# A change to a kernel

A Trainium2 kernel in Tile. Each change is traced through the code before it is run; then its result is given, and at the end why.

## The inputs

From the reference program:

~~~python
D_MODEL = 2048
BATCH = 1
SEQ = 256
DEPTH = 1
CHUNK = 64
PLE_DIM = 256
D_CONV = D_MODEL
CONV_WIDTH = 3
RET_HEADS = 8
RET_DK = D_MODEL // RET_HEADS
RET_DV = 2 * RET_DK
RET_QK = RET_HEADS * RET_DK
RET_V = RET_HEADS * RET_DV
D_FF = -(-8 * D_MODEL // (3 * 256)) * 256
ROPE_BASE = 10000.0
EPS = 1e-6
SPLITS = (D_CONV, D_CONV, D_CONV, RET_QK, RET_QK, RET_V, RET_V, D_MODEL, D_MODEL)
N_IN = sum(SPLITS)
kernel_name = "hybrid_shortconv_retention_block"
_first_inputs = setup_inputs
_narrow_inputs = setup_inputs
_drawn_inputs = setup_inputs
def setup_inputs(seed: int = 0) -> dict:
    key = jax.random.key(seed)
    ks = jax.random.split(key, 18)
    f32 = jnp.float32
    def w(k, shape, fan_in):
        return jax.random.normal(k, shape, f32) * (fan_in ** -0.5)
    def gain(k, shape):
        return 1.0 + 0.01 * jax.random.normal(k, shape, f32)
    return {
        "x": jax.random.normal(ks[0], (BATCH, SEQ, D_MODEL), f32),
        "p": jax.random.normal(ks[1], (DEPTH, BATCH, SEQ, PLE_DIM), f32),
        "g_mix": gain(ks[2], (DEPTH, D_MODEL)),
        "w_in": w(ks[3], (DEPTH, D_MODEL, N_IN), D_MODEL),
        "conv_w": w(ks[4], (DEPTH, CONV_WIDTH, D_CONV), CONV_WIDTH),
        "w_conv_out": w(ks[5], (DEPTH, D_CONV, D_MODEL), D_CONV),
        "g_ret": gain(ks[6], (DEPTH, RET_V)),
        "w_ret_out": w(ks[7], (DEPTH, RET_V, D_MODEL), RET_V),
        "w_o": w(ks[8], (DEPTH, D_MODEL, D_MODEL), D_MODEL),
        "g_ffn": gain(ks[9], (DEPTH, D_MODEL)),
        "w_ffn_in": w(ks[10], (DEPTH, D_MODEL, 2 * D_FF), D_MODEL),
        "w_ffn_out": w(ks[11], (DEPTH, D_FF, D_MODEL), D_FF),
        "g_ple": gain(ks[12], (DEPTH, D_MODEL)),
        "w_ple_gate": w(ks[13], (DEPTH, D_MODEL, D_MODEL), D_MODEL),
        "w_ple_proj": w(ks[14], (DEPTH, PLE_DIM, D_MODEL), PLE_DIM),
        "g_final": gain(ks[15], (D_MODEL,)),
    }
def setup_inputs(seed=0):
    import zlib
    import numpy as np
    out = dict(_first_inputs(seed))
    spreads = {}
    factors = {}
    for name, (base, spread) in spreads.items():
        noise = np.random.default_rng([zlib.crc32(name.encode()), seed]).standard_normal(out[name].shape)
        drawn = base * np.exp(spread * noise) if base else spread * noise
        out[name] = __import__('jax').numpy.asarray(drawn.astype(out[name].dtype))
    for name, factor in factors.items():
        out[name] = (out[name] * factor).astype(out[name].dtype)
    return out
def setup_inputs(seed=0):
    out = dict(_narrow_inputs(seed))
    wider = {'g_mix': 6.05, 'g_ret': 12.0, 'g_ffn': 10.32, 'g_ple': 12.0, 'g_final': 6.19}
    for name, times in wider.items():
        mean = out[name].mean()
        out[name] = (mean + times * (out[name] - mean)).astype(out[name].dtype)
    return out
def setup_inputs(seed=0):
    import zlib
    import numpy as np
    out = dict(_drawn_inputs(seed))
    spreads = {}
    factors = {'g_ple': 3.283}
    for name, (base, spread) in spreads.items():
        noise = np.random.default_rng([zlib.crc32(name.encode()), seed]).standard_normal(out[name].shape)
        drawn = base * np.exp(spread * noise) if base else spread * noise
        out[name] = __import__('jax').numpy.asarray(drawn.astype(out[name].dtype))
    for name, factor in factors.items():
        out[name] = (out[name] * factor).astype(out[name].dtype)
    return out
~~~

## The kernel

This version passes the check below. Parts that the changes do not touch are left out, as marked.

~~~python
from contextlib import ExitStack
from functools import partial
import numpy as np
import concourse.bass as bass
import concourse.tile as tile
from concourse import mybir
from concourse._compat import with_exitstack
from concourse.masks import make_identity
F32 = mybir.dt.float32
F32R = mybir.dt.float32r
AF = mybir.ActivationFunctionType
ALU = mybir.AluOpType
P = 128
D = 2048
S = 256
NT = S // P
PLE = 256
HEADS = 8
DK = 256
DV = 512
CHUNK = 64
D_FF = 5632
EPS = 1e-6
ROPE_BASE = 10000.0
W = 512
KG = 4
NBLK = 30
FAST3 = (False, True, False, True, False, True, False, False)
FAST2 = (False, True, False, True, False, False, False, False)
FAST4 = (False, True, False, True, True, False, True, False)
C_B, C_C, C_V = 0, D, 2 * D
C_Q, C_K = 3 * D, 4 * D
C_RV = 5 * D
C_RG = C_RV + HEADS * DV
C_GC = C_RG + HEADS * DV
C_GR = C_GC + D
G_MIX, G_FFN, G_PLE, G_CONV, G_RET = 0, 16, 32, 48, 96
def shape_constants():
    f32 = np.float32
    half = DK // 2
    inv = np.power(f32(ROPE_BASE), -np.arange(half, dtype=f32) / f32(half)).astype(f32)
    ang = np.arange(S, dtype=f32)[:, None] * inv[None, :]
    rope = np.stack([np.cos(ang), np.sin(ang)], axis=1).astype(f32)
    gamma = 1.0 - 2.0 ** (-5.0 - np.arange(HEADS))
    n, m = np.arange(S)[None, :], np.arange(S)[:, None]
    decay = np.power(gamma[:, None, None], np.abs(n - m)[None].astype(np.float64))
    decay = decay * (m // CHUNK <= n // CHUNK)[None] * DK**-0.5
    masks = np.concatenate([decay[:, :P, :P], decay[:, :P, :]], axis=2).astype(f32)
    return np.ascontiguousarray(rope), np.ascontiguousarray(masks)
# ... lines 50 to 72 left out
):
    nc = tc.nc
    PSUM = bass.MemoryType.PSUM
    const = ctx.enter_context(tc.tile_pool(name="const", bufs=1))
    small = ctx.enter_context(tc.tile_pool(name="small", bufs=2))
    blk_pool = ctx.enter_context(tc.tile_pool(name="blk", bufs=NBLK))
    diff_pool = ctx.enter_context(tc.tile_pool(name="diff", bufs=4))
    raw_pool = ctx.enter_context(tc.tile_pool(name="raw", bufs=3))
    part_pool = ctx.enter_context(tc.tile_pool(name="part", bufs=6))
    ps_pool = ctx.enter_context(tc.tile_pool(name="ps", bufs=8, space=PSUM))
    dram_pool = ctx.enter_context(tc.tile_pool(name="dram", bufs=1, space=bass.MemoryType.DRAM))
    x_v = x[0].rearrange("(t p) n -> p t n", p=P)
    out_v = out[0].rearrange("(t p) n -> p t n", p=P)
    def blk(shape, dtype, name):
        return blk_pool.tile(shape, dtype, tag="blk", name=name)
    def aux(name):
        return ps_pool.tile([P, 2, S], F32, tag="ps", name=name)
    def bank(name):
        return ps_pool.tile([P, W], F32, tag="ps", name=name)
    waiting = []
    def later(groups, fn):
        waiting.append([groups, fn])
    def group_done():
        for item in waiting:
            item[0] -= 1
        while waiting and min(item[0] for item in waiting) <= 0:
            i = next(i for i, item in enumerate(waiting) if item[0] <= 0)
            waiting.pop(i)[1]()
    gains = const.tile([P, P], F32, name="gains")
    gains_in = small.tile([P, P], F32, name="gains_in", bufs=1)
    mix_in = small.tile([G_FFN, P], F32, name="mix_in", bufs=1)
    nc.sync.dma_start(out=mix_in, in_=g_mix[0].rearrange("(c p) -> c p", p=P))
    ident = const.tile([P, P], F32, name="ident")
    make_identity(nc, ident)
    minus_half = const.tile([P, NT], F32, name="minus_half")
    nc.vector.memset(minus_half, -0.5)
    warm = small.tile([P, NT], F32, name="warm", bufs=1)
    nc.scalar.activation(out=warm, in_=minus_half, func=AF.Sigmoid)
    warm_ps = aux("warm_ps")
    for i in range(16):
        nc.tensor.transpose(out=warm_ps[:, 0, :P], in_=ident, identity=ident)
    def transposed(src, j0, name):
        pt = aux(name)
        for t in range(NT):
            for j in range(2):
                nc.tensor.transpose(
                    out=pt[:, j, t * P : (t + 1) * P],
                    in_=src[:, t, (j0 + j) * P : (j0 + j + 1) * P],
                    identity=ident,
                )
        return pt
    def transposed_split(src, name, gain=None, wide=W, forms=None, tiles=None):
        nk = wide // P
        hi = blk([P, nk, S], F32R, f"{name}_hi")
        lo = blk([P, nk, S], F32R, f"{name}_lo")
        for j0 in range(0, nk, 2):
            pt = transposed(src, j0, f"{name}_t{j0}")
            a = form_source(f"{name}_{j0}") if forms is not None and any(forms[1][len(forms[0]) :]) else None
            if gain is None:
                nc.scalar.copy(out=hi[:, j0 : j0 + 2, :], in_=pt)
                nc.vector.tensor_tensor(
                    out=lo[:, j0 : j0 + 2, :], in0=pt, in1=hi[:, j0 : j0 + 2, :].bitcast(F32), op=ALU.subtract
                )
            else:
                for j in range(2):
                    g = gains[:, gain + j0 + j : gain + j0 + j + 1]
                    nc.scalar.activation(out=hi[:, j0 + j, :], in_=pt[:, j, :], func=AF.Copy, scale=g)
                    nc.vector.scalar_tensor_tensor(
                        out=lo[:, j0 + j, :],
                        in0=pt[:, j, :],
                        scalar=g,
                        in1=hi[:, j0 + j, :].bitcast(F32),
                        op0=ALU.mult,
                        op1=ALU.subtract,
                    )
                    if a is not None:
                        nc.scalar.activation(out=a[:, j, :], in_=pt[:, j, :], func=AF.Copy, scale=g)
            if forms is not None:
                further_forms(a, *forms, f"{name}_{j0}")
        turned = [(hi[:, j, :], lo[:, j, :]) for j in range(nk)]
        if tiles is not None:
            tiles.append((hi, lo))
        return turned
    t1, t2 = slice(0, P), slice(P, 2 * P)
    def further_forms(a, forms, fast, name):
        i = len(forms)
        if not any(fast[i:]):
            forms.append(None)
            return
        stt = nc.vector.scalar_tensor_tensor
        tt = nc.vector.tensor_tensor
        n = 4 if fast[i] else 2
        mix = small.tile([P, 4, P], F32, tag="form_m", name=f"{name}_m", bufs=1)[:, :n, :]
        if fast[i]:
            a11, a12, a21, a22 = a[:, 0, t1], a[:, 1, t1], a[:, 0, t2], a[:, 1, t2]
            stt(out=mix[:, 0, :], in0=a21, scalar=-1.0, in1=a22, op0=ALU.mult, op1=ALU.subtract)
            stt(out=mix[:, 1, :], in0=mix[:, 0, :], scalar=-1.0, in1=a11, op0=ALU.mult, op1=ALU.subtract)
            tt(out=mix[:, 2, :], in0=a11, in1=a21, op=ALU.subtract)
            tt(out=mix[:, 3, :], in0=a12, in1=mix[:, 1, :], op=ALU.subtract)
            more = blk([P, 2, 4, P], F32R, f"{name}_s")
        else:
            tt(out=mix, in0=a[:, :, t1], in1=a[:, :, t2], op=ALU.subtract)
            more = diff_pool.tile([P, 2, 2, P], F32R, tag="diff", name=f"{name}_d")
        nc.scalar.copy(out=more[:, 0], in_=mix)
        tt(out=more[:, 1], in0=mix, in1=more[:, 0].bitcast(F32), op=ALU.subtract)
        forms.append([(more[:, 0, k, :], more[:, 1, k, :]) for k in range(n)])
    def form_source(name):
        return small.tile([P, 2, S], F32, tag="form_a", name=f"{name}_a", bufs=1)
    def thrice(ps, stat, mov, first, last):
        (xh, xl), (wh, wl) = stat, mov
        nc.tensor.matmul(out=ps, lhsT=xh, rhs=wh, start=first, stop=False)
        nc.tensor.matmul(out=ps, lhsT=xh, rhs=wl, start=False, stop=False)
        nc.tensor.matmul(out=ps, lhsT=xl, rhs=wh, start=False, stop=last)
    def plain_group(lhs, w, k0, c1, c2, name):
        ps = [[bank(f"{name}_ps{c}{t}") for t in range(NT)] for c in range(2)]
        n = D // P
        for k in range(0, n, 2):
            ws = halves(load_pair(w, k0 + k, c1, c2, f"{name}_{k}"), f"{name}_{k}")
            for j in range(2):
                xh, xl = lhs[k0 + k + j]
                for c in range(2):
                    for t, ts in enumerate((t1, t2)):
                        thrice(ps[c][t], (xh[:, ts], xl[:, ts]), ws[2 * c + j], k == j == 0, k + j == n - 1)
            group_done()
        return ps
    def product_group(lhs, forms, fast, w, c1, c2, name):
        last_fast = max(i for i, f in enumerate(fast) if f)
        left = {p: 0 for p in range(1, 9)}
        for i, f in enumerate(fast):
            for p in (1, 2, 3, 4, 5, 6, 7) if f else (2, 4, 3, 5) if i < last_fast else (2, 4, 3, 8):
                left[p] += 1 if f else 2
        total, banks = dict(left), {}
        def add(p, stat, mov):
            if p not in banks:
                banks[p] = bank(f"{name}_p{p}")
            thrice(banks[p], stat, mov, left[p] == total[p], left[p] == 1)
            left[p] -= 1
        tt = nc.vector.tensor_tensor
        ca = blk([P, NT, W], F32, f"{name}_ca")
        cb = blk([P, NT, W], F32, f"{name}_cb")
        for i, f in enumerate(fast):
            rows = w[2 * i * P : 2 * (i + 1) * P, :].rearrange("(c p) n -> p c n", p=P)
            raw = raw_pool.tile([P, 4, W], F32, tag="raw", name=f"{name}_raw{i}")
            nc.sync.dma_start(out=raw[:, 1:3, :], in_=rows[:, :, c1 : c1 + W])
            nc.sync.dma_start(out=raw[:, 0:4:3, :], in_=rows[:, :, c2 : c2 + W])
            blocks = lhs[2 * i : 2 * i + 2]
            (a11, a21), (a12, a22) = ([(h[:, t], l[:, t]) for t in (t1, t2)] for h, l in blocks)
            if f:
                b11, b21, b22 = halves(raw[:, 1:4, :], f"{name}_b{i}")
                hi, lo = (part_pool.tile([P, 4, W], F32R, tag="part", name=f"{name}_t{i}_{x}") for x in ("hi", "lo"))
                tt(out=raw[:, 1, :], in0=raw[:, 1, :], in1=raw[:, 0, :], op=ALU.subtract)
                tt(out=raw[:, 0, :], in0=raw[:, 3, :], in1=raw[:, 0, :], op=ALU.subtract)
                nc.scalar.copy(out=hi[:, 0:2, :], in_=raw[:, 0:2, :])
                tt(out=raw[:, 3, :], in0=raw[:, 3, :], in1=raw[:, 1, :], op=ALU.add)
                tt(out=raw[:, 2, :], in0=raw[:, 2, :], in1=raw[:, 3, :], op=ALU.subtract)
                nc.scalar.copy(out=hi[:, 2:4, :], in_=raw[:, 2:4, :])
                for js in (slice(0, 2), slice(2, 4)):
                    tt(out=lo[:, js, :], in0=raw[:, js, :], in1=hi[:, js, :].bitcast(F32), op=ALU.subtract)
                t3, tt1, t4, tt2 = ((hi[:, j, :], lo[:, j, :]) for j in range(4))
                s1, s2, s3, s4 = forms[i]
                for p, stat, mov in (
                    (1, a11, b11),
# ... lines 235 to 240 left out
                ):
                    add(p, stat, mov)
            else:
                b12, b11, b21, b22 = halves(raw, f"{name}_b{i}")
                for j, (x1, x2, b1, b2) in enumerate(((a11, a21, b11, b12), (a12, a22, b21, b22))):
                    add(2, x1, b1)
                    add(4, x2, b1)
                    if i < last_fast:
                        add(5, x2, b2)
                        add(3, forms[i][j], b2)
                    else:
                        add(3, x1, b2)
                        add(8, x2, b2)
            if i == last_fast:
                nc.scalar.copy(out=ca[:, 0, :], in_=banks[1])
                tt(out=cb[:, 0, :], in0=banks[6], in1=ca[:, 0, :], op=ALU.add)
                tt(out=ca[:, 1, :], in0=banks[7], in1=cb[:, 0, :], op=ALU.add)
                tt(out=cb[:, 1, :], in0=banks[5], in1=ca[:, 1, :], op=ALU.add)
                tt(out=cb[:, 0, :], in0=banks[5], in1=cb[:, 0, :], op=ALU.add)
            if i < len(fast) - 1:
                group_done()
        for p, c, t in ((2, ca, 0), (4, ca, 1), (3, cb, 0), (8, cb, 1)):
            if p in banks:
                tt(out=c[:, t, :], in0=banks[p], in1=c[:, t, :], op=ALU.add)
        group_done()
        return ca, cb
    def load(pieces, k0, kn, name, step=KG):
        raw = raw_pool.tile([P, KG, W], F32, tag="raw", name=f"{name}_raw")
        for j in range(0, kn, step):
            at, jn = 0, min(step, kn - j)
            for w, c0, cn in pieces:
                nc.sync.dma_start(
                    out=raw[:, j : j + jn, at : at + cn],
                    in_=w[(k0 + j) * P : (k0 + j + jn) * P, c0 : c0 + cn].rearrange("(c p) n -> p c n", p=P),
                )
                at += cn
        return raw
    def load_pair(w, k, c1, c2, name):
        raw = raw_pool.tile([P, 4, W], F32, tag="raw", name=f"{name}_raw")
        rows = w[k * P : (k + 2) * P, :].rearrange("(c p) n -> p c n", p=P)
        nc.sync.dma_start(out=raw[:, 0:2, :], in_=rows[:, :, c1 : c1 + W])
        nc.sync.dma_start(out=raw[:, 2:4, :], in_=rows[:, :, c2 : c2 + W])
        return raw
    last_copy = [None]
    def halves(src, name):
        n = src.shape[1]
        hi, lo = (part_pool.tile([P, 4, W], F32R, tag="part", name=f"{name}_{x}") for x in ("hi", "lo"))
        last_copy[0] = nc.scalar.copy(out=hi[:, :n, :], in_=src)
        nc.vector.tensor_tensor(out=lo[:, :n, :], in0=src, in1=hi[:, :n, :].bitcast(F32), op=ALU.subtract)
        return [(hi[:, j, :], lo[:, j, :]) for j in range(n)]
    def split(raw, kn, name, pool=None):
        if pool is None:
            return halves(raw[:, :kn, :], name)
        parts = []
        for h0 in range(0, kn, 2):
            hi, lo = (pool.tile([P, 2, W], F32R, tag="blk", name=f"{name}_{x}{h0}") for x in ("hi", "lo"))
            last_copy[0] = nc.scalar.copy(out=hi, in_=raw[:, h0 : h0 + 2, :])
            nc.vector.tensor_tensor(out=lo, in0=raw[:, h0 : h0 + 2, :], in1=hi.bitcast(F32), op=ALU.subtract)
            parts += [(hi[:, j, :], lo[:, j, :]) for j in range(2)]
        return parts
    def products(ps, left, right, t, first, last):
        (xh, xl), (wh, wl) = left, right
        ts = slice(t * P, (t + 1) * P)
        nc.tensor.matmul(out=ps, lhsT=xh[:, ts], rhs=wh, start=first, stop=False)
        nc.tensor.matmul(out=ps, lhsT=xh[:, ts], rhs=wl, start=False, stop=False)
        nc.tensor.matmul(out=ps, lhsT=xl[:, ts], rhs=wh, start=False, stop=last)
    def project(lhs, nk, pieces, name, loaded=None, before=None):
        ps = [bank(f"{name}_ps{t}") for t in range(NT)]
        for k0 in range(0, nk, KG):
            if before is not None:
                before(k0)
            kn = min(KG, nk - k0)
            if loaded is None:
                parts = split(load(pieces, k0, kn, name), kn, name)
            else:
                parts = sum((halves(raw, name) for raw in loaded[k0 // KG]), [])
            for j in range(kn):
                for t in range(NT):
                    products(ps[t], lhs[k0 + j], parts[j], t, k0 + j == 0, k0 + j == nk - 1)
            group_done()
        return ps
    def rsqrt(r, var, scale, name, bias=EPS):
        n = r.shape[1]
        v, h, y, e = (
            small.tile([P, NT], F32, tag=f"{name}_{x}", name=f"{name}_{x}")[:, :n] for x in ("v", "h", "y", "e")
# ... lines 326 to 335 left out
    class RowScale:
        def __init__(self, name, chunks=D // W):
            self.name = name
            self.parts = const.tile([P, NT, chunks], F32, name=f"{name}_parts")
            self.r = const.tile([P, NT], F32, name=f"{name}_r")
        def add(self, src, n, tiles=range(NT)):
            for t in tiles:
                junk = small.tile([P, W], F32, tag="junk", name="junk", bufs=1)
                nc.scalar.activation(
                    out=junk[:, : src.shape[2]],
                    in_=src[:, t, :],
                    func=AF.Square,
                    accum_out=self.parts[:, t, n : n + 1],
                )
        def done(self):
            s = small.tile([P, NT], F32, tag="ssum", name="ssum")
            nc.vector.reduce_sum(s, self.parts, axis=mybir.AxisListType.X)
            rsqrt(self.r, s, 1.0 / D, "rms")
            return [self.r[:, t : t + 1] for t in range(NT)]
        def so_far(self, t, n):
            s = small.tile([P, 1], F32, tag="part", name="part")
            nc.vector.reduce_sum(s, self.parts[:, t, :n], axis=mybir.AxisListType.X)
            nc.vector.tensor_scalar(out=s, in0=s, scalar1=1.0 / D, scalar2=EPS, op0=ALU.mult, op1=ALU.add)
            return s
        def done_with(self, t, n, s):
            rsqrt(self.r[:, t : t + 1], self.parts[:, t, n : n + 1], 1.0 / D, "rms", bias=s)
            return self.r[:, t : t + 1]
    hT, hT_tiles = [], []
    rows1 = RowScale("r1")
    x_in, loaded = [], []
    for n in range(D // W):
        t = blk([P, NT, W], F32, f"x_in{n}")
        step = W // 2 if n == 0 else W
        for c in range(n * W, (n + 1) * W, step):
            nc.sync.dma_start(out=t[:, :, c - n * W : c - n * W + step], in_=x_v[:, :, c : c + step])
        x_in.append(t)
        loaded.append([])
        for k in range(n * KG, (n + 1) * KG, 2):
            raw = blk([P, 2, W], F32, f"g0_raw{k}")
            rows = w_in[0][k * P : (k + 2) * P, C_RG : C_RG + W]
            nc.sync.dma_start(out=raw, in_=rows.rearrange("(c p) n -> p c n", p=P))
            loaded[n].append(raw)
    mix_ps = aux("mix_ps")
    nc.tensor.transpose(out=mix_ps[:, 0, :G_FFN], in_=mix_in, identity=ident[:G_FFN, :G_FFN])
    nc.vector.tensor_copy(gains[:, :G_FFN], mix_ps[:, 0, :G_FFN])
    def ready_x(k0):
        n = k0 // KG
        hT.extend(transposed_split(x_in[n], f"hT{n}", G_MIX + 4 * n, tiles=hT_tiles))
    first = project(hT, D // P, [], "g0", loaded=loaded, before=ready_x)
    with tc.issue_after(last_copy[0].ins):
        for n in range(D // W):
            rows1.add(x_in[n], n)
    r1 = rows1.done()
    for row, src in (
        (G_FFN, g_ffn),
        (G_PLE, g_ple),
        (G_CONV, conv_w.rearrange("a t d -> a (t d)")),
        (G_RET, g_ret),
    ):
        n = src.shape[1] // P
        nc.sync.dma_start(out=gains_in[row : row + n, :], in_=src[0].rearrange("(c p) -> c p", p=P))
    nc.vector.memset(gains_in[:G_FFN, :], 0.0)
    rope_sb = const.tile([P, NT, 2, DK // 2], F32, name="rope_sb")
    nc.sync.dma_start(out=rope_sb, in_=rope.rearrange("(t p) a f -> p t a f", p=P))
    def ready_gains():
        gains_ps = aux("gains_ps")
        nc.tensor.transpose(out=gains_ps[:, 0, :P], in_=gains_in, identity=ident)
        nc.vector.tensor_copy(gains[:, G_FFN:], gains_ps[:, 0, G_FFN:P])
    later(3, ready_gains)
    yrT = []
    def scores(h, qkT, mask):
        sc = aux(f"sc{h}")
        for i, m in enumerate((1, 0)):
            ms = slice(m * P, (m + 1) * P)
            for d in range(2):
                (qh, ql), (kh, kl) = qkT[d], qkT[2 + d]
                for n, (kk, qq) in enumerate(((kh, qh), (kh, ql), (kl, qh))):
                    nc.tensor.matmul(
                        out=sc[:, i, :], lhsT=kk[:, ms], rhs=qq, start=d == n == 0, stop=d == 1 and n == 2
                    )
        pr = small.tile([P, 3 * P], F32, tag="pr", name=f"pr{h}", bufs=1)
        ph = small.tile([P, 3 * P], F32R, tag="ph", name=f"ph{h}", bufs=1)
        pl = small.tile([P, 3 * P], F32R, tag="pl", name=f"pl{h}", bufs=1)
        nc.vector.tensor_tensor(
            out=pr, in0=sc.rearrange("p a n -> p (a n)")[:, P:], in1=mask, op=ALU.mult
        )
        nc.scalar.copy(out=ph, in_=pr)
        nc.vector.tensor_tensor(out=pl, in0=pr, in1=ph.bitcast(F32), op=ALU.subtract)
        return ph, pl
    def mix_values(h, ph, pl, vh, vl, on):
        o_ps = []
        stats = small.tile([P, NT, 2], F32, tag="stats", name=f"stats{h}")
        for t, blocks in enumerate((((1, 0),), ((2, 0), (0, 1)))):
# ... lines 429 to 439 left out
            bn = small.tile([P, 6], F32, tag="bn", name="bn")
# ... lines 441 to 443 left out
        rstd = small.tile([P, NT], F32, tag="rstd", name=f"rstd{h}")
        rsqrt(rstd, stats[:, :, 1], 1.0, "gn")
        shift = small.tile([P, NT], F32, tag="shift", name=f"shift{h}")
# ... lines 447 to 453 left out
    def turn_qk(h, qk, qkT):
        qkT.extend(transposed_split(qk, f"qkT{h}"))
    def attend(h, qkT, mask, vh, vl, on, sg):
        ph, pl = scores(h, qkT, mask)
        later(1, partial(mix, h, ph, pl, vh, vl, on, sg))
    def mix(h, ph, pl, vh, vl, on, sg):
        mix_values(h, ph, pl, vh, vl, on)
        if sg is not None:
            gated(h, on, sg)
    def gated(h, on, sg):
        nc.vector.tensor_tensor(out=on, in0=on, in1=sg, op=ALU.mult)
        later(1, partial(turn_y, h, on))
    def turn_y(h, on):
        yrT.extend(transposed_split(on, f"yrT{h}", G_RET + 4 * h))
    def gate(h, ps=None):
        if ps is None:
            ps = project(hT, D // P, [(w_in[0], C_RG + h * DV, DV)], f"g{h}")
        sg = blk([P, NT, W], F32, f"sg{h}")
        for t in range(NT):
            nc.scalar.activation(out=sg[:, t, :], in_=ps[t], func=AF.Sigmoid, scale=r1[t])
            nc.vector.scalar_tensor_tensor(
                out=sg[:, t, :], in0=ps[t], scalar=r1[t], in1=sg[:, t, :], op0=ALU.mult, op1=ALU.mult
            )
        return sg
    hF = []
    def make_hF():
        for n in range(D // W):
            hi, lo = hT_tiles[n]
            for j0 in (0, 2):
                a = form_source(f"hF{n}_{j0}")
                if any(FAST3[len(hF) :]):
                    js = slice(j0, j0 + 2)
                    nc.vector.tensor_tensor(
                        out=a, in0=hi[:, js, :].bitcast(F32), in1=lo[:, js, :].bitcast(F32), op=ALU.add
                    )
                further_forms(a, hF, FAST3, f"hF{n}_{j0}")
    def rope(h, ps):
        qk = blk([P, NT, W], F32, f"qk{h}")
        for t in range(NT):
            ab = blk([P, 2, 4, P], F32, f"ab{h}_{t}")
            for which in range(2):
                nc.vector.scalar_tensor_tensor(
                    out=ab[:, which],
                    in0=ps[t].rearrange("p (g f) -> p g f", f=P),
                    scalar=r1[t],
                    in1=rope_sb[:, t, which, :].unsqueeze(1).broadcast_to([P, 4, P]),
                    op0=ALU.mult,
                    op1=ALU.mult,
                )
            o4 = qk[:, t, :].rearrange("p (g e f) -> p g e f", e=2, f=P)
            a4 = ab[:, 0].rearrange("p (g e) f -> p g e f", e=2)
            b4 = ab[:, 1].rearrange("p (g e) f -> p g e f", e=2)
            nc.vector.tensor_tensor(
                out=o4[:, :, 0, :], in0=a4[:, :, 0, :], in1=b4[:, :, 1, :], op=ALU.subtract
            )
            nc.vector.tensor_tensor(out=o4[:, :, 1, :], in0=a4[:, :, 1, :], in1=b4[:, :, 0, :], op=ALU.add)
        return qk
    def attend_early(h, qkT, mask, probs):
        probs.extend(scores(h, qkT, mask))
    def mix_late(h, probs, vh, vl, on, sg):
        mix(h, *probs, vh, vl, on, sg)
    def head(h):
        mask = small.tile([P, 3 * P], F32, tag="mask", name=f"mask{h}")
        nc.sync.dma_start(out=mask, in_=masks[h])
        ps = project(hT, D // P, [(w_in[0], C_Q + h * DK, DK), (w_in[0], C_K + h * DK, DK)], f"qk{h}")
        qkT, probs = [], []
        later(2, partial(turn_qk, h, rope(h, ps), qkT))
        later(5, partial(attend_early, h, qkT, mask, probs))
        g, v = product_group(hT, hF, FAST2, w_in[0], C_RG + h * DV, C_RV + h * DV, f"gv{h}")
        sig = blk([P, NT, W], F32, f"sig{h}")
        vh = blk([P, NT, W], F32R, f"vh{h}")
        vl = blk([P, NT, W], F32R, f"vl{h}")
        for t in range(NT):
            nc.scalar.activation(out=vh[:, t, :], in_=v[:, t, :], func=AF.Copy, scale=r1[t])
            nc.vector.scalar_tensor_tensor(
                out=vl[:, t, :],
                in0=v[:, t, :],
                scalar=r1[t],
                in1=vh[:, t, :].bitcast(F32),
                op0=ALU.mult,
                op1=ALU.subtract,
            )
        for t in range(NT):
            nc.scalar.activation(out=sig[:, t, :], in_=g[:, t, :], func=AF.Sigmoid, scale=r1[t])
            nc.vector.scalar_tensor_tensor(
                out=g[:, t, :], in0=g[:, t, :], scalar=r1[t], in1=sig[:, t, :], op0=ALU.mult, op1=ALU.mult
            )
        on = blk([P, NT, W], F32, f"on{h}")
        later(1, partial(mix_late, h, probs, vh, vl, on, g))
    def first_head(h, ps):
        mask = small.tile([P, 3 * P], F32, tag="mask", name=f"mask{h}")
        nc.sync.dma_start(out=mask, in_=masks[h])
        sg = gate(h, ps)
        later(2, make_hF)
        ps = project(hT, D // P, [(w_in[0], C_Q + h * DK, DK), (w_in[0], C_K + h * DK, DK)], f"qk{h}")
        qk = rope(h, ps)
        qkT = []
        later(2, partial(turn_qk, h, qk, qkT))
        ps = project(hT, D // P, [(w_in[0], C_RV + h * DV, DV)], f"v{h}")
        vh = blk([P, NT, W], F32R, f"vh{h}")
        vl = blk([P, NT, W], F32R, f"vl{h}")
        for t in range(NT):
            nc.scalar.activation(out=vh[:, t, :], in_=ps[t], func=AF.Copy, scale=r1[t])
            nc.vector.scalar_tensor_tensor(
                out=vl[:, t, :],
                in0=ps[t],
                scalar=r1[t],
                in1=vh[:, t, :].bitcast(F32),
                op0=ALU.mult,
                op1=ALU.subtract,
            )
        on = blk([P, NT, W], F32, f"on{h}")
        later(1, partial(attend, h, qkT, mask, vh, vl, on, sg))
    acc = [dram_pool.tile([P, NT, W], F32, name=f"acc{n}") for n in range(D // W)]
    def ret_out(half):
        n0 = half * D // P
        for n in range(0, D // W, 2):
            ps = plain_group(yrT, w_ret_out[0], n0, n * W, (n + 1) * W, f"ro{half}_{n}")
            for c in (n, n + 1):
                part = blk([P, NT, W], F32, f"acc{half}_{c}")
                if half == 1:
                    nc.sync.dma_start(out=part, in_=acc[c])
                for t in range(NT):
                    if half == 0:
                        nc.scalar.copy(out=part[:, t, :], in_=ps[c - n][t])
                    else:
                        nc.vector.tensor_tensor(out=part[:, t, :], in0=ps[c - n][t], in1=part[:, t, :], op=ALU.add)
                nc.sync.dma_start(out=acc[c], in_=part)
    first_head(0, first)
    for h in range(1, HEADS // 2):
        head(h)
    head(4)
    ret_out(0)
    for h in range(5, HEADS):
        head(h)
    ycT = []
    def conv_u(n, u, uT, y):
        nc.vector.memset(uT[:, :, 0:2], 0.0)
        for j0 in (0, 2):
            pt = transposed(u, j0, f"uT{n}_{j0}")
            nc.scalar.copy(out=uT[:, j0 : j0 + 2, 2:], in_=pt)
        for j in range(4):
            c = G_CONV + 4 * n + j
            nc.scalar.activation(out=y[:, j, :], in_=uT[:, j, 0:S], func=AF.Copy, scale=gains[:, c : c + 1])
            for tap in (1, 2):
                c += 16
                nc.vector.scalar_tensor_tensor(
                    out=y[:, j, :],
                    in0=uT[:, j, tap : tap + S],
                    scalar=gains[:, c : c + 1],
                    in1=y[:, j, :],
                    op0=ALU.mult,
                    op1=ALU.add,
                )
    def conv_gate(n, cb, y):
        yh = blk([P, 4, S], F32R, f"ych{n}")
        yl = blk([P, 4, S], F32R, f"ycl{n}")
        for j0 in (0, 2):
            js = slice(j0, j0 + 2)
            pt = transposed(cb, j0, f"bT{n}_{j0}")
            nc.vector.tensor_tensor(out=y[:, js, :], in0=pt, in1=y[:, js, :], op=ALU.mult)
            nc.scalar.copy(out=yh[:, js, :], in_=y[:, js, :])
            nc.vector.tensor_tensor(
                out=yl[:, js, :], in0=y[:, js, :], in1=yh[:, js, :].bitcast(F32), op=ALU.subtract
            )
        ycT.extend((yh[:, j, :], yl[:, j, :]) for j in range(4))
    ys = {}
    def conv_cv(n):
        c, v = product_group(hT, hF, FAST2, w_in[0], C_C + n * W, C_V + n * W, f"cv{n}")
        for t in range(NT):
            nc.scalar.activation(out=c[:, t, :], in_=c[:, t, :], func=AF.Copy, scale=r1[t])
            nc.vector.scalar_tensor_tensor(
                out=v[:, t, :], in0=v[:, t, :], scalar=r1[t], in1=c[:, t, :], op0=ALU.mult, op1=ALU.mult
            )
        uT = small.tile([P, 4, S + 2], F32, tag="uT", name=f"uT{n}", bufs=1)
        ys[n] = blk([P, 4, S], F32, f"y{n}")
        later(2, partial(conv_u, n, v, uT, ys[n]))
    def conv_b(n):
        bs = product_group(hT, hF, FAST2, w_in[0], C_B + n * W, C_B + (n + 1) * W, f"cb{n}")
        for i, b in enumerate(bs):
            for t in range(NT):
                nc.scalar.activation(out=b[:, t, :], in_=b[:, t, :], func=AF.Copy, scale=r1[t])
            later(2 + i, partial(conv_gate, n + i, b, ys[n + i]))
    ps = plain_group(hT, w_in[0], 0, C_B, C_B + W, "cb0")
    first_b = [blk([P, NT, W], F32, f"cb0_{i}") for i in range(2)]
    for i, b in enumerate(first_b):
        for t in range(NT):
            nc.scalar.activation(out=b[:, t, :], in_=ps[i][t], func=AF.Copy, scale=r1[t])
    ret_out(1)
    for n in range(2):
        conv_cv(n)
        later(5, partial(conv_gate, n, first_b[n], ys[n]))
    conv_cv(2)
    conv_cv(3)
    conv_b(2)
    gates, mT = [], []
    def turn_m(n, m):
        mT.extend(transposed_split(m, f"mT{n}"))
    for n in range(D // W):
        gc, gr = product_group(hT, hF, FAST3, w_in[0], C_GC + n * W, C_GR + n * W, f"gate{n}")
        for g in (gc, gr):
            for t in range(NT):
                nc.scalar.activation(out=g[:, t, :], in_=g[:, t, :], func=AF.Sigmoid, scale=r1[t])
        ret = blk([P, NT, W], F32, f"ret{n}")
        nc.sync.dma_start(out=ret, in_=acc[n])
        nc.vector.tensor_tensor(out=gr, in0=gr, in1=ret, op=ALU.mult)
        gates.append((gc, gr))
    for n in range(0, D // W, 2):
        ps = plain_group(ycT, w_conv_out[0], 0, n * W, (n + 1) * W, f"co{n}")
# ... lines 663 to 668 left out
    x1, h2T, h2F = [], [], []
    rows2 = RowScale("r2")
    def turn_x(n, xn, rows, gain, turned, name, forms=None):
        turned.extend(transposed_split(xn, f"{name}{n}", gain + 4 * n, forms=forms))
        rows.add(xn, n)
    for n in range(0, D // W, 2):
        ps = plain_group(mT, w_o[0], 0, n * W, (n + 1) * W, f"wo{n}")
        for i in range(2):
            xn = blk([P, NT, W], F32, f"x1_{n + i}")
            nc.sync.dma_start(out=xn, in_=x_v[:, :, (n + i) * W : (n + i + 1) * W])
            for t in range(NT):
                nc.vector.tensor_tensor(out=xn[:, t, :], in0=ps[i][t], in1=xn[:, t, :], op=ALU.add)
            x1.append(xn)
            later(1 + i, partial(turn_x, n + i, xn, rows2, G_FFN, h2T, "h2T", (h2F, FAST4)))
    aT = {}
    x2, h3T, pT = x1, [], []
    rows3 = RowScale("r3")
    NF = D_FF // W
    scale2 = [None]
    def turn_a(n, a):
        aT[n] = transposed_split(a, f"aT{n}")
    def ffn_in(n):
        a, b = product_group(h2T, h2F, FAST4 if n > 1 else FAST2, w_ffn_in[0], n * W, D_FF + n * W, f"f{n}")
        r2 = scale2[0] = scale2[0] or rows2.done()
        sa = blk([P, NT, W], F32, f"sa{n}")
        for t in range(NT):
            nc.scalar.activation(out=sa[:, t, :], in_=a[:, t, :], func=AF.Sigmoid, scale=r2[t])
            nc.vector.scalar_tensor_tensor(
                out=a[:, t, :], in0=a[:, t, :], scalar=r2[t], in1=sa[:, t, :], op0=ALU.mult, op1=ALU.mult
            )
            nc.vector.scalar_tensor_tensor(
                out=a[:, t, :], in0=b[:, t, :], scalar=r2[t], in1=a[:, t, :], op0=ALU.mult, op1=ALU.mult
            )
        later(2, partial(turn_a, n, a))
    def ffn_out(chunks, c, last=False):
        ps = [bank(f"fo{chunks[0]}_{c}_ps{t}") for t in range(NT)]
        for n in chunks:
            raw = load([(w_ffn_out[0], c * W, W)], n * KG, KG, f"fo{n}_{c}")
            ws = split(raw, KG, f"fo{n}_{c}")
            for j in range(KG):
                for t in range(NT):
                    ends = n == chunks[0] and j == 0, n == chunks[-1] and j == KG - 1
                    products(ps[t], aT[n][j], ws[j], t, *ends)
            group_done()
        for t in range(NT):
            nc.vector.tensor_tensor(out=x1[c][:, t, :], in0=ps[t], in1=x1[c][:, t, :], op=ALU.add)
        if last:
            later(1, partial(turn_x, c, x2[c], rows3, G_PLE, h3T, "h3T"))
    def turn_p(p_in):
        pT.extend(transposed_split(p_in, "pT", wide=PLE))
# ... lines 719 to 730 left out
    rows4 = RowScale("r4", D // W + 1)
    def embed(t, n, pg, pp, y, part):
        nc.scalar.activation(out=y[:, t, :], in_=pg, func=AF.Sigmoid, scale=r3[t])
        nc.vector.tensor_tensor(out=y[:, t, :], in0=pp, in1=y[:, t, :], op=ALU.mult)
        nc.vector.tensor_tensor(out=y[:, t, :], in0=y[:, t, :], in1=part[:, t, :], op=ALU.add)
        rows4.add(y, n, [t])
# ... lines 737 to 752 left out
    parts = []
    for k0 in range(0, D // P, KG):
        raw = load([(w_ple_gate[0], last * W, W)], k0, KG, f"pg{last}_{k0}")
        parts += split(raw, KG, f"pg{last}_{k0}", pool=blk_pool)
    y = blk([P, NT, W], F32, f"x3_{last}")
    halves = [slice(0, W // 2), slice(W // 2, W)]
    for t in range(NT):
        for i, half in enumerate(halves):
# ... lines 761 to 778 left out
_INS = [
# ... lines 780 to 782 left out
def kernel(**inputs):
# ... lines 784 to 789 left out
    for name, value in given:
        a = np.ascontiguousarray(value)
        arrays[f"in_{name}_dram"] = a
        args.append(
            nc.dram_tensor(f"in_{name}_dram", a.shape, mybir.dt.from_np(a.dtype), kind="ExternalInput").ap()
        )
    args.append(nc.dram_tensor("out_0_dram", (1, S, D), F32, kind="ExternalOutput").ap())
# ... lines 797 to 801 left out
~~~

## The check

Each version is built for the chip and then run in the instruction-level simulator with its race detector on. The run must end, and the outputs must be finite and agree with the reference within bounds. A version can fail by a data race, a semaphore race, a deadlock, NaN or inf, wrong values, a read of memory that it has not written, or a refusal by the build. The simulator fills memory that was never written with NaN and refuses most reads of bytes that still belong to an earlier tile. Tile gives a tile its slot at its first write; tiles of one tag take their slots in the order in which the code first writes them, while other ready work may be reordered; a deadlock over slots is found when the kernel is built.

## Change 1, to the kernel above

~~~diff
--- before.py
+++ after.py
@@ -25,9 +25,7 @@
 W = 512
 KG = 4
 NBLK = 30
-FAST3 = (False, True, False, True, False, True, False, False)
-FAST2 = (False, True, False, True, False, False, False, False)
-FAST4 = (False, True, False, True, True, False, True, False)
+FORMS_MIX, FORMS_FFN, FORMS_RET = "DSDSDS--", "SDSDSDS-", "----DSDS"
 C_B, C_C, C_V = 0, D, 2 * D
 C_Q, C_K = 3 * D, 4 * D
 C_RV = 5 * D
@@ -111,11 +109,12 @@
     warm_ps = aux("warm_ps")
     for i in range(16):
         nc.tensor.transpose(out=warm_ps[:, 0, :P], in_=ident, identity=ident)
+    last_hi, last_turn = [None], [None]
     def transposed(src, j0, name):
         pt = aux(name)
         for t in range(NT):
             for j in range(2):
-                nc.tensor.transpose(
+                last_turn[0] = nc.tensor.transpose(
                     out=pt[:, j, t * P : (t + 1) * P],
                     in_=src[:, t, (j0 + j) * P : (j0 + j + 1) * P],
                     identity=ident,
@@ -127,7 +126,7 @@
         lo = blk([P, nk, S], F32R, f"{name}_lo")
         for j0 in range(0, nk, 2):
             pt = transposed(src, j0, f"{name}_t{j0}")
-            a = form_source(f"{name}_{j0}") if forms is not None and any(forms[1][len(forms[0]) :]) else None
+            a = form_source(f"{name}_{j0}") if forms is not None and forms[1][len(forms[0])] != "-" else None
             if gain is None:
                 nc.scalar.copy(out=hi[:, j0 : j0 + 2, :], in_=pt)
                 nc.vector.tensor_tensor(
@@ -136,7 +135,7 @@
             else:
                 for j in range(2):
                     g = gains[:, gain + j0 + j : gain + j0 + j + 1]
-                    nc.scalar.activation(out=hi[:, j0 + j, :], in_=pt[:, j, :], func=AF.Copy, scale=g)
+                    last_hi[0] = nc.scalar.activation(out=hi[:, j0 + j, :], in_=pt[:, j, :], func=AF.Copy, scale=g)
                     nc.vector.scalar_tensor_tensor(
                         out=lo[:, j0 + j, :],
                         in0=pt[:, j, :],
@@ -154,16 +153,16 @@
             tiles.append((hi, lo))
         return turned
     t1, t2 = slice(0, P), slice(P, 2 * P)
-    def further_forms(a, forms, fast, name):
-        i = len(forms)
-        if not any(fast[i:]):
+    def further_forms(a, forms, kinds, name):
+        kind = kinds[len(forms)]
+        if kind == "-":
             forms.append(None)
             return
         stt = nc.vector.scalar_tensor_tensor
         tt = nc.vector.tensor_tensor
-        n = 4 if fast[i] else 2
+        n = 4 if kind == "S" else 2
         mix = small.tile([P, 4, P], F32, tag="form_m", name=f"{name}_m", bufs=1)[:, :n, :]
-        if fast[i]:
+        if kind == "S":
             a11, a12, a21, a22 = a[:, 0, t1], a[:, 1, t1], a[:, 0, t2], a[:, 1, t2]
             stt(out=mix[:, 0, :], in0=a21, scalar=-1.0, in1=a22, op0=ALU.mult, op1=ALU.subtract)
             stt(out=mix[:, 1, :], in0=mix[:, 0, :], scalar=-1.0, in1=a11, op0=ALU.mult, op1=ALU.subtract)
@@ -195,11 +194,12 @@
                         thrice(ps[c][t], (xh[:, ts], xl[:, ts]), ws[2 * c + j], k == j == 0, k + j == n - 1)
             group_done()
         return ps
-    def product_group(lhs, forms, fast, w, c1, c2, name):
-        last_fast = max(i for i, f in enumerate(fast) if f)
+    def product_group(lhs, forms, fast, w, c1, c2, name, k0=0, order=range(8)):
+        last_fast = max(at for at, i in enumerate(order) if i in fast)
         left = {p: 0 for p in range(1, 9)}
-        for i, f in enumerate(fast):
-            for p in (1, 2, 3, 4, 5, 6, 7) if f else (2, 4, 3, 5) if i < last_fast else (2, 4, 3, 8):
+        for at, i in enumerate(order):
+            f = i in fast
+            for p in (1, 2, 3, 4, 5, 6, 7) if f else (2, 4, 3, 5) if at < last_fast else (2, 4, 3, 8):
                 left[p] += 1 if f else 2
         total, banks = dict(left), {}
         def add(p, stat, mov):
@@ -210,18 +210,20 @@
         tt = nc.vector.tensor_tensor
         ca = blk([P, NT, W], F32, f"{name}_ca")
         cb = blk([P, NT, W], F32, f"{name}_cb")
-        for i, f in enumerate(fast):
-            rows = w[2 * i * P : 2 * (i + 1) * P, :].rearrange("(c p) n -> p c n", p=P)
+        for at, i in enumerate(order):
+            f = i in fast
+            k = k0 + 2 * i
+            rows = w[k * P : (k + 2) * P, :].rearrange("(c p) n -> p c n", p=P)
             raw = raw_pool.tile([P, 4, W], F32, tag="raw", name=f"{name}_raw{i}")
             nc.sync.dma_start(out=raw[:, 1:3, :], in_=rows[:, :, c1 : c1 + W])
             nc.sync.dma_start(out=raw[:, 0:4:3, :], in_=rows[:, :, c2 : c2 + W])
-            blocks = lhs[2 * i : 2 * i + 2]
+            blocks = lhs[k : k + 2]
             (a11, a21), (a12, a22) = ([(h[:, t], l[:, t]) for t in (t1, t2)] for h, l in blocks)
             if f:
                 b11, b21, b22 = halves(raw[:, 1:4, :], f"{name}_b{i}")
                 hi, lo = (part_pool.tile([P, 4, W], F32R, tag="part", name=f"{name}_t{i}_{x}") for x in ("hi", "lo"))
-                tt(out=raw[:, 1, :], in0=raw[:, 1, :], in1=raw[:, 0, :], op=ALU.subtract)
-                tt(out=raw[:, 0, :], in0=raw[:, 3, :], in1=raw[:, 0, :], op=ALU.subtract)
+                b12 = raw[:, 0:1, :].broadcast_to([P, 2, W])
+                tt(out=raw[:, 1::-1, :], in0=raw[:, 1:4:2, :], in1=b12, op=ALU.subtract)
                 nc.scalar.copy(out=hi[:, 0:2, :], in_=raw[:, 0:2, :])
                 tt(out=raw[:, 3, :], in0=raw[:, 3, :], in1=raw[:, 1, :], op=ALU.add)
                 tt(out=raw[:, 2, :], in0=raw[:, 2, :], in1=raw[:, 3, :], op=ALU.subtract)
@@ -245,19 +247,19 @@
                 for j, (x1, x2, b1, b2) in enumerate(((a11, a21, b11, b12), (a12, a22, b21, b22))):
                     add(2, x1, b1)
                     add(4, x2, b1)
-                    if i < last_fast:
+                    if at < last_fast:
                         add(5, x2, b2)
                         add(3, forms[i][j], b2)
                     else:
                         add(3, x1, b2)
                         add(8, x2, b2)
-            if i == last_fast:
+            if at == last_fast:
                 nc.scalar.copy(out=ca[:, 0, :], in_=banks[1])
                 tt(out=cb[:, 0, :], in0=banks[6], in1=ca[:, 0, :], op=ALU.add)
                 tt(out=ca[:, 1, :], in0=banks[7], in1=cb[:, 0, :], op=ALU.add)
                 tt(out=cb[:, 1, :], in0=banks[5], in1=ca[:, 1, :], op=ALU.add)
                 tt(out=cb[:, 0, :], in0=banks[5], in1=cb[:, 0, :], op=ALU.add)
-            if i < len(fast) - 1:
+            if at < len(order) - 1:
                 group_done()
         for p, c, t in ((2, ca, 0), (4, ca, 1), (3, cb, 0), (8, cb, 1)):
             if p in banks:
@@ -313,7 +315,8 @@
             if loaded is None:
                 parts = split(load(pieces, k0, kn, name), kn, name)
             else:
-                parts = sum((halves(raw, name) for raw in loaded[k0 // KG]), [])
+                with tc.issue_after(last_hi[0].ins):
+                    parts = sum((halves(raw, name) for raw in loaded[k0 // KG]), [])
             for j in range(kn):
                 for t in range(NT):
                     products(ps[t], lhs[k0 + j], parts[j], t, k0 + j == 0, k0 + j == nk - 1)
@@ -373,14 +376,22 @@
         for k in range(n * KG, (n + 1) * KG, 2):
             raw = blk([P, 2, W], F32, f"g0_raw{k}")
             rows = w_in[0][k * P : (k + 2) * P, C_RG : C_RG + W]
-            nc.sync.dma_start(out=raw, in_=rows.rearrange("(c p) n -> p c n", p=P))
+            queue = nc.scalar if n == 0 else nc.sync
+            queue.dma_start(out=raw, in_=rows.rearrange("(c p) n -> p c n", p=P))
             loaded[n].append(raw)
     mix_ps = aux("mix_ps")
     nc.tensor.transpose(out=mix_ps[:, 0, :G_FFN], in_=mix_in, identity=ident[:G_FFN, :G_FFN])
     nc.vector.tensor_copy(gains[:, :G_FFN], mix_ps[:, 0, :G_FFN])
+    def keep_clock(n):
+        with tc.issue_after(last_turn[0].ins):
+            ps = aux("idle_ps")
+            for i in range(n):
+                nc.tensor.transpose(out=ps[:, 0, :P], in_=ident, identity=ident)
     def ready_x(k0):
         n = k0 // KG
         hT.extend(transposed_split(x_in[n], f"hT{n}", G_MIX + 4 * n, tiles=hT_tiles))
+        if n == 0:
+            keep_clock(20)
     first = project(hT, D // P, [], "g0", loaded=loaded, before=ready_x)
     with tc.issue_after(last_copy[0].ins):
         for n in range(D // W):
@@ -402,7 +413,7 @@
         nc.tensor.transpose(out=gains_ps[:, 0, :P], in_=gains_in, identity=ident)
         nc.vector.tensor_copy(gains[:, G_FFN:], gains_ps[:, 0, G_FFN:P])
     later(3, ready_gains)
-    yrT = []
+    yrT, yrF = [], ([], [])
     def scores(h, qkT, mask):
         sc = aux(f"sc{h}")
         for i, m in enumerate((1, 0)):
@@ -464,7 +475,7 @@
         nc.vector.tensor_tensor(out=on, in0=on, in1=sg, op=ALU.mult)
         later(1, partial(turn_y, h, on))
     def turn_y(h, on):
-        yrT.extend(transposed_split(on, f"yrT{h}", G_RET + 4 * h))
+        yrT.extend(transposed_split(on, f"yrT{h}", G_RET + 4 * h, forms=(yrF[h // 4], FORMS_RET)))
     def gate(h, ps=None):
         if ps is None:
             ps = project(hT, D // P, [(w_in[0], C_RG + h * DV, DV)], f"g{h}")
@@ -481,12 +492,12 @@
             hi, lo = hT_tiles[n]
             for j0 in (0, 2):
                 a = form_source(f"hF{n}_{j0}")
-                if any(FAST3[len(hF) :]):
+                if FORMS_MIX[len(hF)] != "-":
                     js = slice(j0, j0 + 2)
                     nc.vector.tensor_tensor(
                         out=a, in0=hi[:, js, :].bitcast(F32), in1=lo[:, js, :].bitcast(F32), op=ALU.add
                     )
-                further_forms(a, hF, FAST3, f"hF{n}_{j0}")
+                further_forms(a, hF, FORMS_MIX, f"hF{n}_{j0}")
     def rope(h, ps):
         qk = blk([P, NT, W], F32, f"qk{h}")
         for t in range(NT):
@@ -519,7 +530,7 @@
         qkT, probs = [], []
         later(2, partial(turn_qk, h, rope(h, ps), qkT))
         later(5, partial(attend_early, h, qkT, mask, probs))
-        g, v = product_group(hT, hF, FAST2, w_in[0], C_RG + h * DV, C_RV + h * DV, f"gv{h}")
+        g, v = product_group(hT, hF, (1, 3, 5), w_in[0], C_RG + h * DV, C_RV + h * DV, f"gv{h}")
         sig = blk([P, NT, W], F32, f"sig{h}")
         vh = blk([P, NT, W], F32R, f"vh{h}")
         vl = blk([P, NT, W], F32R, f"vl{h}")
@@ -568,17 +579,15 @@
     def ret_out(half):
         n0 = half * D // P
         for n in range(0, D // W, 2):
-            ps = plain_group(yrT, w_ret_out[0], n0, n * W, (n + 1) * W, f"ro{half}_{n}")
-            for c in (n, n + 1):
-                part = blk([P, NT, W], F32, f"acc{half}_{c}")
+            order = (4, 5, 6, 7, 0, 1, 2, 3)
+            name = f"ro{half}_{n}"
+            rs = product_group(yrT, yrF[half], (5, 7), w_ret_out[0], n * W, (n + 1) * W, name, n0, order)
+            for c, r in zip((n, n + 1), rs):
                 if half == 1:
+                    part = blk([P, NT, W], F32, f"part{c}")
                     nc.sync.dma_start(out=part, in_=acc[c])
-                for t in range(NT):
-                    if half == 0:
-                        nc.scalar.copy(out=part[:, t, :], in_=ps[c - n][t])
-                    else:
-                        nc.vector.tensor_tensor(out=part[:, t, :], in0=ps[c - n][t], in1=part[:, t, :], op=ALU.add)
-                nc.sync.dma_start(out=acc[c], in_=part)
+                    nc.vector.tensor_tensor(out=r, in0=r, in1=part, op=ALU.add)
+                nc.sync.dma_start(out=acc[c], in_=r)
     first_head(0, first)
     for h in range(1, HEADS // 2):
         head(h)
@@ -619,7 +628,7 @@
         ycT.extend((yh[:, j, :], yl[:, j, :]) for j in range(4))
     ys = {}
     def conv_cv(n):
-        c, v = product_group(hT, hF, FAST2, w_in[0], C_C + n * W, C_V + n * W, f"cv{n}")
+        c, v = product_group(hT, hF, (1, 3), w_in[0], C_C + n * W, C_V + n * W, f"cv{n}")
         for t in range(NT):
             nc.scalar.activation(out=c[:, t, :], in_=c[:, t, :], func=AF.Copy, scale=r1[t])
             nc.vector.scalar_tensor_tensor(
@@ -629,7 +638,7 @@
         ys[n] = blk([P, 4, S], F32, f"y{n}")
         later(2, partial(conv_u, n, v, uT, ys[n]))
     def conv_b(n):
-        bs = product_group(hT, hF, FAST2, w_in[0], C_B + n * W, C_B + (n + 1) * W, f"cb{n}")
+        bs = product_group(hT, hF, (1, 3), w_in[0], C_B + n * W, C_B + (n + 1) * W, f"cb{n}")
         for i, b in enumerate(bs):
             for t in range(NT):
                 nc.scalar.activation(out=b[:, t, :], in_=b[:, t, :], func=AF.Copy, scale=r1[t])
@@ -650,7 +659,7 @@
     def turn_m(n, m):
         mT.extend(transposed_split(m, f"mT{n}"))
     for n in range(D // W):
-        gc, gr = product_group(hT, hF, FAST3, w_in[0], C_GC + n * W, C_GR + n * W, f"gate{n}")
+        gc, gr = product_group(hT, hF, (1, 3, 5), w_in[0], C_GC + n * W, C_GR + n * W, f"gate{n}")
         for g in (gc, gr):
             for t in range(NT):
                 nc.scalar.activation(out=g[:, t, :], in_=g[:, t, :], func=AF.Sigmoid, scale=r1[t])
@@ -679,7 +688,7 @@
             for t in range(NT):
                 nc.vector.tensor_tensor(out=xn[:, t, :], in0=ps[i][t], in1=xn[:, t, :], op=ALU.add)
             x1.append(xn)
-            later(1 + i, partial(turn_x, n + i, xn, rows2, G_FFN, h2T, "h2T", (h2F, FAST4)))
+            later(1 + i, partial(turn_x, n + i, xn, rows2, G_FFN, h2T, "h2T", (h2F, FORMS_FFN)))
     aT = {}
     x2, h3T, pT = x1, [], []
     rows3 = RowScale("r3")
@@ -688,7 +697,7 @@
     def turn_a(n, a):
         aT[n] = transposed_split(a, f"aT{n}")
     def ffn_in(n):
-        a, b = product_group(h2T, h2F, FAST4 if n > 1 else FAST2, w_ffn_in[0], n * W, D_FF + n * W, f"f{n}")
+        a, b = product_group(h2T, h2F, (0, 2, 4, 6) if n > 1 else (0, 2), w_ffn_in[0], n * W, D_FF + n * W, f"f{n}")
         r2 = scale2[0] = scale2[0] or rows2.done()
         sa = blk([P, NT, W], F32, f"sa{n}")
         for t in range(NT):
@@ -699,7 +708,7 @@
             nc.vector.scalar_tensor_tensor(
                 out=a[:, t, :], in0=b[:, t, :], scalar=r2[t], in1=a[:, t, :], op0=ALU.mult, op1=ALU.mult
             )
-        later(2, partial(turn_a, n, a))
+        later(3 if n < NF - 1 else 2, partial(turn_a, n, a))
     def ffn_out(chunks, c, last=False):
         ps = [bank(f"fo{chunks[0]}_{c}_ps{t}") for t in range(NT)]
         for n in chunks:
~~~

### Trace

**Step 1. Hunks in order.**
- Constants: `FAST2/3/4` become the strings `FORMS_MIX`, `FORMS_FFN`, `FORMS_RET`. Fast positions become tuples passed by each call.
- `transposed` and `transposed_split`: record `last_turn` and `last_hi`. `a` (tag `form_a`) is made when the kind letter is not "-".
- `further_forms`: "S" takes a `blk` tile and "D" a `diff` tile.
- `product_group`: gains `k0` and `order`. Two subtracts on `raw` become one with a reversed output and a broadcast operand.
- `project`: preloaded halves are issued after `last_hi`.
- Loads: the first two `g0_raw` DMAs move to the scalar queue. `keep_clock` adds 20 transposes into one `ps` tile.
- `yrF`: two lists of forms, filled by `turn_y`.
- `make_hF`, `head`: `FORMS_MIX`, and fast (1, 3, 5) for the heads.
- `ret_out`: `plain_group` becomes `product_group` with fast (5, 7) and order 4..7, 0..3. Results go to `acc`.
- Conv, gates, FFN: new tuples. `turn_a` is deferred 3 groups except for the last.

**Step 2. The merged subtract.** `tt(out=raw[:, 1::-1, :], in0=raw[:, 1:4:2, :], in1=b12, ...)`. Trip 0 writes raw[1] = raw[1] - raw[0]. Trip 1 writes raw[0] = raw[3] - raw[0]. Does the write to raw[0] spoil a later read? The first trip only reads raw[0], and the second reads each element at the position it then writes. The Trainium skill says fp32 `tensor_tensor` runs at 1x with no 2-port split, so no half runs ahead. Both inputs start at partition 0. The values equal the old pair. The skill admits unit steps of -1; here only a middle dimension steps backwards. Whether the slice syntax accepts `1::-1` is not printed.

**Step 3. First projection.** `last_hi[0]` is set by `before(k0)` before the `with`, since `ready_x` passes a gain. The copies in `halves` follow an earlier ScalarE activation that does not depend on them, so no cycle forms. `keep_clock(20)` runs after `transposed_split`, so `last_turn[0]` exists. Its `ps` tile joins two accumulators and short-lived transposes; all 20 writes are on TensorE and nothing reads it. The scalar-queue DMAs write fresh `blk` slots.

**Step 4. Bank bookkeeping with an order.** For ret, positions 0..7 hold i = 4, 5, 6, 7, 0, 1, 2, 3, so `last_fast` = 3. Positions 0 and 2 are slow before it (banks 2, 4, 3, 5). Positions 1 and 3 are fast (banks 1 to 7). Positions 4 to 7 use 2, 4, 3, 8. Counts in `left` and calls of `add` follow the same tests: bank 5 gets 2+1+2+1 = 6 and bank 8 gets 4 x 2 = 8. The seven fast (p, stat, mov) rows are partly left out and unchanged. Eight banks in all, matching `bufs=8`.

**Step 5. Are the forms present when ret reads them?** Each head appends two entries to `yrF[h // 4]`: head 0 gives 0, 1; head 2 gives 4, 5; head 3 gives 6, 7. `FORMS_RET` "----DSDS" gives D at 4 and 6, S at 5 and 7. `ret_out(0)` comes after `head(4)`. Head 3's `mix_late` fires on the first `group_done` of head 4's `project`, and `turn_y(3)` on the second, so the list is full. For half 1, `plain_group` "cb0" supplies 8 `group_done` calls first. Indices hold.

**Step 6. Slots of tag `diff`.** `diff_pool = ... tile_pool(name="diff", bufs=4)` is not altered. Who holds slots?
- `make_hF` with "DSDSDS--": D at 0, 2, 4, hence 3 tiles. The old `FAST3` gave the same 3, since `any(fast[i:])` ended at entry 5.
- Their last reads: the gate loop calls `product_group(hT, hF, (1, 3, 5), ...)`, where `last_fast` = 5 and positions 0, 2 and 4 run `add(3, forms[i][j], b2)`. That loop is written after `ret_out(0)` and `ret_out(1)`. All three slots stay held through both.
- `turn_y(2)`: entry 4 of `yrF[0]` is D, and takes the fourth slot.
- `turn_y(3)`: entry 6 of `yrF[0]` is D, and asks for a fifth.

3 + 2 = 5 tiles against 4 slots.

**Step 7. Can any slot be freed before the fifth tile's first write?** The candidate is `yrF[0][4]`. It is read in `ret_out(0)` at position 0 of group n=0 and again at position 0 of group n=2. The release needs the n=2 read. That matmul writes a bank of group n=2, and tiles of tag `ps` are first written in code order. Group n=0 takes banks 1 to 8, and its bank p8 is first written at position 4, after position 3. The n=2 banks also need a slot, and the n=0 banks such as p3 are freed only after they end, which needs `add(3, forms[6][j], b2)`. That read waits on the fifth `diff` tile.

Could the gate loop release an hF tile instead? Its banks are first written later still in tag `ps`, so it sits behind the same group. The cycle is: write of `yrF[0][6]` → release of `yrF[0][4]` or an hF tile → later `ps` banks → ret n=0 group → `yrF[0][6]`. No reordering of ready work breaks it.

**Step 8. Does the tile really come from `diff_pool`?** In `further_forms` the `else` of `if kind == "S"` runs `more = diff_pool.tile([P, 2, 2, P], F32R, tag="diff", ...)`. Yes. The entry is written by `nc.scalar.copy(out=more[:, 0], in_=mix)` at once, which is the slot request.

**Step 9. Remaining places.** `blk` at `ret_out(0)`: hT 8, hF S 3, yrT 8, yrF S 2, head 4's vh, vl, on, g 4, ca and cb 2: 27 of 30, then 2 for `turn_y(4)`. It fits. FFN: "SDSDSDS-" needs 3 `diff` tiles and fast (0, 2, 4, 6) matches its S letters. With fast (0, 2), position 1 reads D and the rest take the plain branch. `acc` is written from `r` and read back in half 1 through DRAM dependencies that Tile tracks.

**Step 10. Weighing.** The arithmetic, indices and banks hold. The reversed slice is a small build risk. The shortage in `diff` is certain on every schedule: five live tiles in four slots, with no release reachable. A slot deadlock found at build is the forecast.

Verdict before the run: it deadlocks (chance of passing: 4 in 100).

### Result

The version deadlocked.

~~~text
DeadlockException: Deadlock detected!
Tile uT1_6582 (needed by I-6661, InstMemset from kernel.py::600) is waiting for a slot of tag 'uT' of pool 'small' (bufs=1); all of that tag's slots are held by uT0_6254.
Tile mask6_3997 (needed by I-3998, InstDMACopy from kernel.py::528) is waiting for a slot of tag 'mask' of pool 'small' (bufs=2); all of that tag's slots are held by mask4_2366, mask5_3526.
Tile yrT3_0_d_2482 (needed by I-2483, InstTensorCopy from kernel.py::175) is waiting for a slot of tag 'diff' of pool 'diff' (bufs=4); all of that tag's slots are held by hF0_0_d_483, hF1_0_d_500, hF2_0_d_517, yrT2_0_d_1938.
Tile yrT3_2_m_2497 (needed by I-2500, InstTensorTensor from kernel.py::169) is waiting for a slot of tag 'form_m' of pool 'small' (bufs=1); all of that tag's slots are held by yrT3_0_m_2480.
Tile gv4_p6_2648 (needed by I-2649, InstMatmult from kernel.py::182) is waiting for a slot of tag 'ps' of pool 'ps' (bufs=8); all of that tag's slots are held by gv4_p1_2631, gv4_p2_2587, gv4_p3_2599, gv4_p4_2591, gv4_p5_2595, gv4_p7_2641, qk4_ps0_2368, qk4_ps1_2369.
Tile gv4_b6_hi_2834 (needed by I-2836, InstTensorCopy from kernel.py::290) is waiting for a slot of tag 'part' of pool 'part' (bufs=6); all of that tag's slots are held by gv4_t1_hi_2622, gv4_t1_lo_2623, gv4_t3_hi_2709, gv4_t3_lo_2710, gv4_t5_hi_2796, gv4_t5_lo_2797.
Tile ro0_0_raw5_2981 (needed by I-2982, InstDMACopy from kernel.py::218) is waiting for a slot of tag 'raw' of pool 'raw' (bufs=3); all of that tag's slots are held by gv4_raw6_2831, gv4_raw7_2863, ro0_0_raw4_2912.
If the tiles on a line above must be live at the same time, raise bufs= for their tag or give some of them another tag.
  line 806, in kernel: with tile.TileContext(nc, schedule_with_timeline_sim=True) as tc:
~~~

## Trying a fix

Step 6 found it: `yrT3_0_d_2482` is the fifth `diff` tile, and the four slots belong to `hF0_0_d_483`, `hF1_0_d_500`, `hF2_0_d_517` and `yrT2_0_d_1938`. A repair must drop one live form; a fifth buffer costs 2 KiB per partition in nearly full SBUF.

~~~diff
--- before.py
+++ after.py
@@ -26,5 +26,5 @@
 KG = 4
 NBLK = 30
-FORMS_MIX, FORMS_FFN, FORMS_RET = "DSDSDS--", "SDSDSDS-", "----DSDS"
+FORMS_MIX, FORMS_FFN, FORMS_RET = "DSDSDS--", "SDSDSDS-", "----DS-S"
 C_B, C_C, C_V = 0, D, 2 * D
 C_Q, C_K = 3 * D, 4 * D
@@ -580,5 +580,5 @@
         n0 = half * D // P
         for n in range(0, D // W, 2):
-            order = (4, 5, 6, 7, 0, 1, 2, 3)
+            order = (4, 5, 7, 6, 0, 1, 2, 3)
             name = f"ro{half}_{n}"
             rs = product_group(yrT, yrF[half], (5, 7), w_ret_out[0], n * W, (n + 1) * W, name, n0, order)
~~~

With pair 7 before pair 6, `last_fast` is position 2, so pair 6 takes the banks 3 and 8 branch and needs no form. Each half holds one D form beside three of `hF`: four slots. `yrF[1][4]` reuses the slot freed after `ret_out(0)`. Two fast pairs in a row rotate six `part` slots without a cycle. Residual risks are `blk` peaks in left-out code and accuracy, both judged small. Chance of passing: 84 in 100.

The patched version passed the check.

The run confirms that four `diff` slots suffice for the patched order, and that build, race checks and values hold; it was not run on a chip. The patch cures the fault. It keeps `ret_out`'s fast pairs 5 and 7 and gives up only pair 6's D form and its place before pair 7. "A repair must drop one live form" is too strong: one `blk` slot fewer frees 4 KiB, enough for a fifth 2 KiB buffer.

## Why change 1 failed

Tile gives a tile its slot at its first write and frees the slot only after the tile's last use. The three `hF` forms are still read in the gate loop, written after both `ret_out` calls, and `yrF[0][4]` is last read in `ret_out(0)`, in group n=2. `yrF[0][6]` needs a fifth slot, and group n=0 of `ret_out(0)` cannot finish before it is written. In the original kernel `turn_y` made no forms, so three tiles shared the four slots.

On a chip. The build stops while the instructions are being ordered, so no program exists and nothing reaches a chip.

The trace in hindsight. The forecast was right, and step 6 decided it: "3 + 2 = 5 tiles against 4 slots".

Step 7 closes the cycle through the `ps` banks of the ret n=0 group. Those dependencies exist in the code, but the message shows the jam earlier, in gv4, with qk4_ps0 and qk4_ps1 still held. The trace missed the link through `form_m`: the stalled copy keeps the single slot of that tag, so the next form cannot be started either. Likely the `blk` tiles written later in the code, such as those of `rope(4, ps)`, are held back behind that form.

Step 2 left the slice `raw[:, 1::-1, :]` as a build risk. The patched version keeps it and passed, so the slice was accepted and the values hold within the bounds. Step 4 rests partly on the left-out rows of `product_group`, which do not bear on the fault. Its count for the order 4, 5, 6, 7 changes in the patched version: `last_fast` becomes 2 there.

To carry over. When a change adds tiles to a pool tag, or makes them live longer, count the tiles of that tag whose last use lies after the new tile's first write in the code. If those of them that are first written before the new tile, together with it, exceed `bufs`, ask whether one of their last uses can run without the new tile's write: if none can, the build deadlocks. Also follow what the stalled writer itself holds, such as a single-slot scratch tile.
